# A change to a kernel

A Trainium2 kernel in Tile. Each change is traced through the code before it is run; then its result is given, and at the end why.

## The inputs

From the reference program:

~~~python
D_MODEL = 1024
BATCH = 1
SEQ = 1024
DEPTH = 1
SWA_Q_HEADS = 8
SWA_KV_HEADS = 2
SWA_GROUP = SWA_Q_HEADS // SWA_KV_HEADS
FOX_HEADS = 8
HEAD_DIM = D_MODEL // (SWA_Q_HEADS + FOX_HEADS)
D_SWA = SWA_Q_HEADS * HEAD_DIM
D_SWA_KV = SWA_KV_HEADS * HEAD_DIM
D_FOX = FOX_HEADS * HEAD_DIM
D_MIX = D_SWA + D_FOX
WINDOW = 128
BLOCK = 128
D_FF = 2816
MACARON = 0.5
ALPHA = (2.0 * DEPTH) ** 0.25
BETA = (8.0 * DEPTH) ** -0.25
LN_EPS = 1e-5
RMS_EPS = 1e-6
N_MODS = 9
IN_SPLITS = (D_SWA, D_SWA_KV, D_SWA_KV, D_FOX, D_FOX, D_FOX, FOX_HEADS)
D_IN = D_SWA + 2 * D_SWA_KV + 3 * D_FOX + FOX_HEADS
kernel_name = "hymba_swa_sink_fox_macaron_deepnorm_adaln"
_drawn_inputs = setup_inputs
def setup_inputs(seed: int = 0) -> dict:
    key = jax.random.key(seed)
    ks = jax.random.split(key, 32)
    f32 = jnp.float32
    L, D = DEPTH, D_MODEL
    nrm = lambda k, shape: jax.random.normal(k, shape, f32)
    x = nrm(ks[0], (BATCH, SEQ, D))
    c = nrm(ks[1], (BATCH, D))
    w_ada = nrm(ks[2], (L, D, N_MODS * D)) * (0.5 * D ** -0.5)
    b_ada = nrm(ks[3], (L, N_MODS * D)) * 0.01
    ffn1_w_gate = nrm(ks[4], (L, D, D_FF)) * D ** -0.5
    ffn1_w_up = nrm(ks[5], (L, D, D_FF)) * D ** -0.5
    ffn1_w_down = nrm(ks[6], (L, D_FF, D)) * (BETA * D_FF ** -0.5)
    w_q_a = nrm(ks[7], (L, D, D_SWA)) * D ** -0.5
    w_k_a = nrm(ks[8], (L, D, D_SWA_KV)) * D ** -0.5
    w_v_a = nrm(ks[9], (L, D, D_SWA_KV)) * (BETA * D ** -0.5)
    w_q_b = nrm(ks[10], (L, D, D_FOX)) * D ** -0.5
    w_k_b = nrm(ks[11], (L, D, D_FOX)) * D ** -0.5
    w_v_b = nrm(ks[12], (L, D, D_FOX)) * (BETA * D ** -0.5)
    w_f = nrm(ks[13], (L, D, FOX_HEADS)) * D ** -0.5
    w_in = jnp.concatenate([w_q_a, w_k_a, w_v_a, w_q_b, w_k_b, w_v_b, w_f], axis=-1)
    b_forget = 2.0 + 0.5 * nrm(ks[14], (L, FOX_HEADS))
    swa_sinks = 0.5 * nrm(ks[15], (L, SWA_Q_HEADS))
    grp_gain = 1.0 + 0.02 * nrm(ks[16], (L, D_MIX))
    w_out = nrm(ks[17], (L, D_MIX, D)) * (BETA * D_MIX ** -0.5)
    ffn2_w_gate = nrm(ks[18], (L, D, D_FF)) * D ** -0.5
    ffn2_w_up = nrm(ks[19], (L, D, D_FF)) * D ** -0.5
    ffn2_w_down = nrm(ks[20], (L, D_FF, D)) * (BETA * D_FF ** -0.5)
    ln1_g = 1.0 + 0.02 * nrm(ks[21], (L, D))
    ln1_b = 0.02 * nrm(ks[22], (L, D))
    ln2_g = 1.0 + 0.02 * nrm(ks[23], (L, D))
    ln2_b = 0.02 * nrm(ks[24], (L, D))
    ln3_g = 1.0 + 0.02 * nrm(ks[25], (L, D))
    ln3_b = 0.02 * nrm(ks[26], (L, D))
    return {"x": x, "c": c, "w_ada": w_ada, "b_ada": b_ada,
            "ffn1_w_gate": ffn1_w_gate, "ffn1_w_up": ffn1_w_up, "ffn1_w_down": ffn1_w_down,
            "w_in": w_in, "b_forget": b_forget, "swa_sinks": swa_sinks,
            "grp_gain": grp_gain, "w_out": w_out,
            "ffn2_w_gate": ffn2_w_gate, "ffn2_w_up": ffn2_w_up, "ffn2_w_down": ffn2_w_down,
            "ln1_g": ln1_g, "ln1_b": ln1_b, "ln2_g": ln2_g, "ln2_b": ln2_b,
            "ln3_g": ln3_g, "ln3_b": ln3_b}
def setup_inputs(seed=0):
    import zlib
    import numpy as np
    out = dict(_drawn_inputs(seed))
    spreads = {}
    factors = {'b_ada': 4.163,
     'swa_sinks': 6.107,
     'grp_gain': 16.62,
     'ln2_g': 2.862,
     'ln2_b': 2.816,
     'ln3_g': 7.774,
     'ln3_b': 7.832}
    for name, (base, spread) in spreads.items():
        noise = np.random.default_rng([zlib.crc32(name.encode()), seed]).standard_normal(out[name].shape)
        drawn = base * np.exp(spread * noise) if base else spread * noise
        out[name] = __import__('jax').numpy.asarray(drawn.astype(out[name].dtype))
    for name, factor in factors.items():
        out[name] = (out[name] * factor).astype(out[name].dtype)
    return out
~~~

## The kernel

This version passes the check below. Parts that the changes do not touch are left out, as marked.

~~~python
import math
import concourse.bass as bass
import concourse.tile as tile
from concourse import mybir
from concourse._compat import with_exitstack
F32 = mybir.dt.float32
F32R = mybir.dt.float32r
AF = mybir.ActivationFunctionType
ALU = mybir.AluOpType
PSUM = bass.MemoryType.PSUM
DRAM = bass.MemoryType.DRAM
P = 128
D = 1024
S = 1024
HT = 512
KD = D // P
NT = S // P
DFF = 2816
NF = DFF // P
NG = NF // 2
HD = 64
NH = 8
ALPHA = 2.0 ** 0.25
LN_EPS = 1e-5
RMS_EPS = 1e-6
BIG = 1e30
QS = 1.0 / math.sqrt(HD)
NV1 = 5 * HD
NV2 = 5 * HD + NH
TAIL = 2
LOOK = 1
SECOND = 3
EARLY = 3
RATIO = 1.25
RATIO2 = 0.3
KEEP = 8
RING = dict(h=(14, 8192), z=(4, 4096), q=(4, 4096), w=(6, 4096), u=(6, 2048), t=(7, 2048), b=(2, 4096))
BANK = dict(mm=3, o=1, y=2, tp=2)
@with_exitstack
def layer_kernel(ctx, tc, xT, x, c, adaT, adab, wg1, wu1, wd1, wqk, wv1, wv2, bf, sinks,
                 gain, wout, wg2, wu2, wd2, lnrow, lncol, consts, albias, out):
    nc = tc.nc
    V, A, G, T, DMA = nc.vector, nc.scalar, nc.gpsimd, nc.tensor, nc.sync
    sb = ctx.enter_context(tc.tile_pool(name="sb", bufs=1))
    ps = ctx.enter_context(tc.tile_pool(name="ps", bufs=1, space=PSUM))
    dr = ctx.enter_context(tc.tile_pool(name="dr", bufs=1, space=DRAM))
    uid = [0]
    def mk(pool, shape, dt, tag, bufs):
        uid[0] += 1
        return pool.tile(shape, dt, tag=tag, name=f"{tag}_{uid[0]}", bufs=bufs)
    def st(tag, shape, dt=F32):
        assert 4 * math.prod(shape[1:]) <= RING[tag][1], (tag, shape)
        return mk(sb, shape, dt, tag, RING[tag][0])
    def const(shape, name, dt=F32):
        return sb.tile(shape, dt, tag=name, name=name, bufs=1)
    def small(shape, tag, bufs=2):
        return mk(sb, shape, F32, "s_" + tag, bufs)
    def psum(tag):
        return mk(ps, [P, HT], F32, tag, BANK[tag])
    def dram(shape, name, dt=F32):
        return dr.tile(shape, dt, tag=name, name=name, bufs=1)
# ... lines 62 to 64 left out
    ones = const([P, P], "ones")
    nhalf = const([P, 8], "nhalf")
    bcol = const([P, 72], "bcol")
    modc = const([P, 72], "modc")
    lnc = const([P, 6, KD], "lnc")
    gaincol = const([P, KD], "gaincol")
    bfb = const([P, NH], "bfb")
    sinkb = const([P, NH], "sinkb")
    nsink = const([P, NH], "nsink")
    def mod(m):
        return modc[:, m * KD:(m + 1) * KD]
    def mod_b(m):
        return bcol[:, m * KD:(m + 1) * KD]
    def split(hi, lo, src):
        A.copy(hi, src)
        V.tensor_tensor(lo, src, hi.bitcast(F32), ALU.subtract)
    def mm3(o, lh, ll, rh, rl, start, stop, more=False):
        T.matmul(o, lh, rh, start=start, stop=False, skip_group_check=more)
        T.matmul(o, lh, rl, start=False, stop=False, skip_group_check=more)
        T.matmul(o, ll, rh, start=False, stop=stop, skip_group_check=more)
    def halves(t):
        return [t[:, :HT], t[:, HT:]]
    def htiles():
        return [st("h", [P, 4, HT], F32R) for _ in range(2)]
    silu = st("b", [P, D])
    def ada_mul(w, j):
        m = j // KD
        s = 0.125 if m in (2, 8) else 0.5
        V.tensor_tensor_reduce(w, w, silu, scale=s, scalar=bcol[:, j:j + 1], op0=ALU.mult,
                               op1=ALU.add, accum_out=modc[:, j:j + 1])
    def ada_block(m, d):
        j = m * KD + d
        w = st("q", [P, D])
        DMA.dma_start(w, adaT[j * P:(j + 1) * P, :])
        ada_mul(w, j)
    gate_row = dram([3, KD, P], "gate_row")
    def gate_store(i, m):
        pt = psum("tp")
        T.transpose(pt[:KD, :P], mod(m), ident)
        r = small([32, P], "row", 1)[:KD]
        A.copy(r, pt[:KD, :P])
        DMA.dma_start(gate_row[i], r)
    def gate_load(i):
        g = st("b", [P, D])
        DMA.dma_start(g, gate_row[i].rearrange("a b -> (a b)").partition_broadcast(P))
        return g
    def rows2(i, scale=None, ring="h"):
        rr = [st("b", [P, D]) for _ in range(2)] if ring == "b" else [st("h", [P, 2, D])]
        rr = rr if ring == "b" else [rr[0][:, q] for q in range(2)]
        for q in range(2):
            DMA.dma_start(rr[q], lnrow[i + q].partition_broadcast(P))
            if scale is not None:
                A.mul(rr[q], rr[q], scale)
        return rr
    begun_stats = {}
    def ln_early(k, src):
        begun_stats[k] = small([P, 2, 6], "bn2", 4)
        V.bn_stats(begun_stats[k][:, 1], src[:, HT:])
# ... lines 123 to 135 left out
    def ln_norm(src, k=None):
        mv, rs = ln_stats(src, k)
        V.tensor_scalar(src, src, mv[:, 0:1], rs, op0=ALU.subtract, op1=ALU.mult)
    def fold_mod(i, msh, msc, name):
        scc = const([P, KD], name + "_sc")
        shc = const([P, KD], name + "_sh")
        V.tensor_tensor(scc, lnc[:, 2 * i], mod(msc), ALU.mult)
        V.tensor_tensor(shc, lnc[:, 2 * i + 1], mod(msc), ALU.mult)
        V.tensor_tensor(shc, shc, mod(msh), ALU.add)
        return scc, shc
    def ht_chunk(zn, m, d, dst):
        pt = psum("tp")
        for k in range(4):
            T.transpose(pt[:, k * P:(k + 1) * P], zn[k][:, d * P:(d + 1) * P], ident)
        A.activation(dst, pt, AF.Identity, bias=m[1][:, d:d + 1], scale=m[0][:, d:d + 1])
    ANAMES = ("A11", "S1", "A12", "A22", "S2", "S3", "S4")
    aT = [dram([7, NG, P, HT], f"aT{i}") for i in range(2)]
    def a_store(ai, g, a):
        def store(n, src, eng=DMA):
            i = ANAMES.index(n)
            eng.dma_start(aT[ai][i:i + 2, g].rearrange("q p c -> p q c"), src.rearrange("p (q c) -> p q c", q=2))
        (a11, a21), (a12, a22) = halves(a[0]), halves(a[1])
        s = st("b", [P, S])
        s4 = st("t", [P, HT])
        s2, s3 = halves(s)
        V.tensor_tensor(s3, a11, a21, ALU.subtract)
        V.tensor_tensor(a21, a21, a22, ALU.add)
# ... lines 163 to 167 left out
        DMA.dma_start(aT[ai][6, g], s4)
    def t_sum(n, hd, ops, d, eng):
        b11, b12 = halves(hd[d])
        b21, b22 = halves(hd[d + 4])
        if n == "T1":
            t = b11
            eng.tensor_tensor(t, b12, b11, ALU.subtract)
        elif n == "T2":
            t = st("t", [P, HT])
            eng.tensor_tensor(t, b22, b11, ALU.subtract)
        elif n == "T3":
            t = b12
            eng.tensor_tensor(t, b22, b12, ALU.subtract)
        else:
            t = b21
            eng.tensor_tensor(t, b21, ops["sT2", d], ALU.subtract)
        ops["s" + n, d] = t
    def t_split(n, ops, d):
        if n not in ops:
            ops[n] = htiles()
        split(ops[n][0][:, d], ops[n][1][:, d], ops["s" + n, d])
    ORDER = (1, 6, 2, 5, 7, 3, 4)
    ORDER0 = (6, 5, 3, 7, 4)
    def w_ops(w, c, order=ORDER):
        r = {}
        for i in range(2 if 6 in order else 1):
            for k in range(2):
                t = st("u", [P, 4 * P])
                DMA.dma_start(t, w[c + i, :, 4 * k:4 * k + 4, :].rearrange("p a b -> p (a b)"))
                r[i, k] = t
        res = {}
        def put(name, src):
            o = st("w", [P, 2, 4 * P], F32R)
            split(o[:, 0], o[:, 1], src)
            res[name] = o
        src = {1: r[0, 0], 2: r[0, 1], 3: r[0, 1], 4: r.get((1, 1)), 7: r.get((1, 0))}
        for i in order:
            if i in (5, 6) and 5 not in src:
                s1, s2 = st("t", [P, 4 * P]), st("t", [P, 4 * P])
                V.tensor_tensor(s1, r[1, 0], r[1, 1], ALU.add)
                V.tensor_tensor(s2, s1, r[0, 0], ALU.subtract)
                src[5], src[6] = s1, s2
            if i == 7:
                V.tensor_tensor(r[1, 0], r[0, 0], r[1, 0], ALU.subtract)
            if i == 3:
                V.tensor_tensor(r[0, 1], r[0, 1], s2, ALU.subtract)
            put(i, src[i])
        return res
    BOP = {1: "B11", 2: "B21", 3: "B22", 4: "T4", 5: "T1", 6: "T2", 7: "T3"}
    BANKS = "y mm y o mm y mm".split()
    def product(i, wo, ops, bank):
        p = psum(bank)
        w, (bh, bl) = wo[i], ops[BOP[i]]
        for d in range(4):
            ds = slice(d * P, (d + 1) * P)
            mm3(p, w[:, 0, ds], w[:, 1, ds], bh[:, d], bl[:, d], d == 0, d == 3)
        return p
    beside = []
    class Seven:
        def __init__(self, ops, use):
            self.ops, self.use, self.n, self.wo = ops, use, 0, {}
        def run(self, order, hold=None):
            for i in order:
                p = product(i, self.wo, self.ops, BANKS[self.n])
                self.n += 1
                mark = None
                if i == 1:
                    self.p1, self.c11 = halves(st("b", [P, S])) if hold == "b" else [st("t", [P, HT])] * 2
                    if hold == "t":
                        self.c11 = st("t", [P, HT])
                    A.copy(self.p1, p)
                elif i == 2:
                    mark = V.tensor_tensor(self.c11, p, self.p1, ALU.add)
                    if not hold:
                        self.use(0, 0, self.c11)
                elif i == 6:
                    self.u2 = st("t", [P, HT])
                    mark = V.tensor_tensor(self.u2, p, self.p1, ALU.add)
                elif i == 5:
                    self.u4 = st("t", [P, HT])
                    mark = V.tensor_tensor(self.u4, p, self.u2, ALU.add)
                elif i == 7:
                    t = st("t", [P, HT])
                    V.tensor_tensor(t, p, self.u4, ALU.add)
                    mark = V.tensor_tensor(self.u2, p, self.u2, ALU.add)
                    self.use(1, 1, t)
                elif i == 3:
                    t = self.u4 if self.c11 is self.p1 else st("t", [P, HT])
                    mark = V.tensor_tensor(t, p, self.u4, ALU.add)
                    self.use(0, 1, t)
                else:
                    mark = V.tensor_tensor(self.u2, p, self.u2, ALU.add)
                    self.use(1, 0, self.u2)
                if beside and mark is not None:
                    beside[0](mark.ins)
    def gu_pair(ops):
        a = []
        def use_gate(j, hf, t):
            if not a:
                a.extend(st("z", [P, S]) for _ in range(2))
            s = halves(a[j])[hf]
            A.activation(s, t, AF.Tanh, scale=0.5)
            V.scalar_tensor_tensor(s, s, 1.0, t, op0=ALU.add, op1=ALU.mult)
        def use_up(j, hf, t):
            s = halves(a[j])[hf]
            V.tensor_tensor(s, s, t, ALU.mult)
        return a, Seven(ops, use_gate), Seven(ops, use_up)
    def gate_up(wg, wu, ops, ai, g0, wo, a=None, begun=()):
        ahead = list(begun)
        def order_of(s):
            return ORDER0 if s.n else ORDER
        def go(s):
            if s.n:
                s.use(0, 0, s.c11)
            s.run(order_of(s))
        for g in range(g0, NG):
            prev = a
            a, sg, su = ahead.pop(0) if ahead else gu_pair(ops)
            sg.wo.update(wo)
            su.wo.update(w_ops(wu, 2 * g, order_of(su)))
            go(sg)
            if prev:
                a_store(ai, g - 1, prev)
            wo = w_ops(wg, 2 * g + 2, order_of(ahead[0][1]) if ahead else ORDER) if g + 1 < NG else None
            go(su)
        a_store(ai, NG - 1, a)
    DOWN = (("A11", "B11"), ("A12", "B21"), ("S2", "T2"), ("S1", "T1"), ("S4", "B22"), ("S3", "T3"), ("A22", "T4"))
    PBANKS = {0: "tp tp y y", 1: "mm mm mm o", 5: "mm mm mm o"}
    AHEAD = 6
    def down(ai, wd, gate, alpha, load, steps_a, tail=TAIL, early=None):
        cols = [slice(0, HT), slice(HT, D)]
        raw = {}
        mixed = {}
        def home(kind, g):
            if g < 8:
                if g % 4 == 0:
                    raw[kind, g // 4] = st("h", [P, 4, HT])
# ... lines 305 to 314 left out
        def weight(kind, g):
            if kind in ("B11", "B21"):
                return home(kind, g)
            b11, b21, b22, b12 = (raw.get((k, 0, g)) for k in ("B11", "B21", "B22", "B12"))
            if kind == "T2":
                V.tensor_tensor(b11, b12, b11, ALU.subtract)
                t = st("t", [P, HT])
                V.tensor_tensor(t, b22, b11, ALU.subtract)
                V.tensor_tensor(b21, b21, t, ALU.subtract)
                return t
            if kind == "T1":
                V.tensor_tensor(b12, b22, b12, ALU.subtract)
            return {"T1": b11, "B22": b22, "T3": b12, "T4": b21}[kind]
        def operands(an, bn, g, ring):
            if ring == "h":
                t = st("h", [P, 2, 2, HT], F32R)
                a, w = t[:, 0], t[:, 1]
            else:
                a, w = (st(q, [P, 2, HT], F32R) for q in (ring[0], ring[-1]))
            r = st("u", [P, HT])
            DMA.dma_start(r, aT[ai][ANAMES.index(an), g])
            split(a[:, 0], a[:, 1], r)
            split(w[:, 0], w[:, 1], weight(bn, g))
            return a, w
        def stash():
            return st("h", [P, 4, HT])
        def add_to(xt, k, n, s, src=None):
            y = xt[k][:, cols[n]]
            V.tensor_tensor(s, s if src is None else src, gate[:, cols[n]], ALU.mult)
            V.scalar_tensor_tensor(y, y, alpha, s, op0=ALU.mult, op1=ALU.add)
        def ring(i, g):
            if i < 4:
                return "zw"
            return "h" if (g >= NG - tail if i == 6 else i > 4 and g % 2 == 0) else "w"
        plan = [(i, g) for i in range(7) for g in range(NG)]
        made = []
        def get(i, g):
            while len(made) < min(i * NG + g + 1 + (LOOK if i < 5 else 3), len(plan)):
                j, h = plan[len(made)]
                if len(made) >= AHEAD and coming:
                    home(*coming.pop(0))
                made.append(operands(*DOWN[j], h, ring(j, h)))
            return made[i * NG + g]
        todo = []
        xs = []
        sets = {}
        def pop():
            if todo:
                for f in todo.pop(0):
                    f()
        for i in range(7):
            if i in PBANKS:
                sets[i in (1, 5)] = [psum(q) for q in PBANKS[i].split()]
            banks = sets[i in (1, 5, 6)]
            more = i not in PBANKS
            def mul(a, w, g, k):
                mm3(banks[k], a[:, 0, k * P:(k + 1) * P], a[:, 1, k * P:(k + 1) * P], w[:, 0], w[:, 1],
                    g == 0 and not more, g == NG - 1, more)
            tl = tail if i == 6 else 1
            for g in range(NG - tl):
# ... lines 375 to 377 left out
                if i in (0, 4) and 2 <= g < 6:
                    if g == 2:
                        xs.append([])
                    xs[-1].append(load(i // 4, g - 2))
                pop()
            aw = [get(i, g) for g in range(NG - tl, NG)]
# ... lines 384 to 391 left out
            for k in range(4):
# ... lines 393 to 403 left out
                elif i == 6:
                    for _ in range(3):
                        pop()
                    s = xs[1][k][:, cols[0]]
                    V.tensor_tensor(b, b, gate[:, cols[0]], ALU.mult)
                    V.tensor_tensor(s, s, b, ALU.add)
            if i == 1:
                todo = [[lambda k=k: add_to(xs[0], k, 0, c[:, k])] for k in range(4)]
            elif i == 4:
                todo = [[lambda k=k, b=banks[k]: add_to(xs[0], k, 1, c[:, k], b)] for k in range(4)] + steps_a(xs[0])
            elif i == 5:
                def second(k):
                    V.tensor_tensor(u4[:, k], u4[:, k], p7[:, k], ALU.add)
                    add_to(xs[1], k, 1, u4[:, k])
                    if early:
                        early(k, xs[1][k])
                z = [[lambda k=k: second(k)] for k in range(4)]
                z += [[lambda k=k: add_to(xs[1], k, 0, u[:, k])] for k in range(4)]
                for j in range(8):
                    if j < len(todo):
                        todo[j] = z[j] + todo[j]
                    else:
                        todo.append(z[j])
        while todo:
            pop()
        return xs[1]
    for n in range(2):
        cs = slice(n * HT, (n + 1) * HT)
        DMA.dma_start(silu[:, cs], c[0, cs].partition_broadcast(P))
        th = st("t", [P, HT])
        A.activation(th, silu[:, cs], AF.Tanh, scale=0.5)
        V.scalar_tensor_tensor(silu[:, cs], th, 1.0, silu[:, cs], op0=ALU.add, op1=ALU.mult)
    DMA.dma_start(bcol, adab)
    for m in (1, 4, 7, 2, 5, 8):
        V.tensor_scalar(mod_b(m), mod_b(m), 1.0, 0.25 if m in (2, 8) else 1.0, op0=ALU.add, op1=ALU.mult)
    def weight_std(w, c, tag):
        res = []
        full = None if tag == "t" else [st(tag, [P, KD, P], F32R) for _ in range(2)]
        def load(k):
            r = st("u", [P, 4, P])
            DMA.dma_start(r, w[c, :, 4 * k:4 * k + 4, :])
            if full:
                hi, lo = (f[:, 4 * k:4 * k + 4] for f in full)
            else:
                hi, lo = (st(tag, [P, 4, P], F32R) for _ in range(2))
            split(hi, lo, r)
            res.extend((hi[:, d], lo[:, d]) for d in range(4))
        return res, load
    def weight_all(w, c, tag):
        res, load = weight_std(w, c, tag)
        load(0)
        load(1)
        return res
    def start_ffn1():
        ops = {}
        hd = []
        blk = {}
        w0 = w1 = None
        p0 = [[psum("mm"), psum("mm")], [psum("mm"), psum("o")]]
        p1 = [[psum("y"), psum("y")], [psum("tp"), psum("tp")]]
        ada = {}
        def fetch(d):
            if d < KD:
                ada[d] = st("h", [P, 2, D])
                for m in range(2):
                    j = m * KD + d
                    DMA.dma_start(ada[d][:, m], adaT[j * P:(j + 1) * P, :])
                hd.append(st("z" if d < 4 else "q", [P, S]))
                DMA.dma_start(hd[d], xT[d * P:(d + 1) * P, :])
        def modulation(d):
            if d < KD:
                for m in range(2):
                    ada_mul(ada[d][:, m], m * KD + d)
        fetch(0)
        modulation(0)
        for d in range(KD):
            t = hd[d]
            if d:
                fetch(d + 1)
            if d in (0, SECOND):
                if d == 0:
                    w0 = [weight_std(wg1, 0, "w"), weight_std(wu1, 0, "w")]
                for _, load in w0:
                    load(d > 0)
            if d == 0:
                fetch(1)
            A.activation(t, t, AF.Identity, bias=modc[:, d:d + 1], scale=modc[:, KD + d:KD + d + 1])
            if d % 4 == 0:
                for hf in range(2):
                    blk[d // 4, hf] = htiles()
            for hf in range(2):
                hi, lo = blk[d // 4, hf]
                split(hi[:, d % 4], lo[:, d % 4], halves(t)[hf])
            if d in (0, SECOND):
                if d == 0:
                    w1 = [weight_std(wg1, 1, "w"), weight_std(wu1, 1, "t")]
                for _, load in w1:
                    load(d > 0)
            modulation(d + 1)
            for w, p in ((w0, p0), (w1, p1)):
                for q in range(2):
                    for hf in range(2):
                        hi, lo = blk[d // 4, hf]
                        mm3(p[q][hf], *w[q][0][d], hi[:, d % 4], lo[:, d % 4], d == 0, d == KD - 1)
            if d >= 4:
                for n in ("T1", "T2", "T3", "T4"):
                    t_sum(n, hd, ops, d - 4, V)
                for n in ("T1", "T2"):
                    t_split(n, ops, d - 4)
        ops["B11"], ops["B21"], ops["B22"] = blk[0, 0], blk[1, 0], blk[1, 1]
        a = []
        for j, p in enumerate((p0, p1)):
            a.append(st("z", [P, S]))
            for hf in range(2):
                t = halves(a[j])[hf]
                A.activation(t, p[0][hf], AF.Tanh, scale=0.5)
                V.scalar_tensor_tensor(t, t, 1.0, p[0][hf], op0=ALU.add, op1=ALU.mult)
                V.tensor_tensor(t, t, p[1][hf], ALU.mult)
        wo = w_ops(wg1, 2)
        for n in ("T3", "T4"):
            for d in range(4):
                t_split(n, ops, d)
        return ops, wo, a
    ops1, wo1, a1 = start_ffn1()
    DMA.dma_start(ident, consts[0])
    DMA.dma_start(upper, consts[1])
    DMA.dma_start(cmask, consts[2])
    DMA.dma_start(lnc, lncol)
    DMA.dma_start(gaincol, gain)
    DMA.dma_start(bfb, bf[0].partition_broadcast(P))
    DMA.dma_start(sinkb, sinks[0].partition_broadcast(P))
    V.memset(ones, 1.0)
    V.memset(nhalf, -0.5)
    V.tensor_scalar(nsink, sinkb, -1.0, None, op0=ALU.mult)
    rest = [(m, d) for m in range(2, 9) for d in range(KD)]
    rows_due = []
    pace = [0, 0]
    def more_ada(after, every):
        pace[0] += every
        if pace[0] < 120:
            return
        pace[0] -= 120
        while rows_due:
            gate_store(*rows_due.pop(0))
        if rest:
            m, d = rest.pop(0)
            with tc.issue_after(after):
                ada_block(m, d)
            if d == KD - 1 and m in (2, 5, 8):
                rows_due.append(((2, 5, 8).index(m), m))
    def last_rows():
        while rows_due:
            gate_store(*rows_due.pop(0))
    beside.append(lambda ins: more_ada(ins, 57))
    gate_up(wg1, wu1, ops1, 0, 1, wo1, a1)
    beside.clear()
    last_rows()
    xpark = [dram([S, D], f"xpark{i}") for i in range(2)]
    def tok(t):
        return slice(t * P, (t + 1) * P)
    def load_x1(hf, k):
        zt = st("qz"[hf], [P, D])
        DMA.dma_start(zt, x[tok(hf * 4 + k), :])
        return zt
    def affine(zt, rows):
        V.tensor_tensor(zt, zt, rows[0], ALU.mult)
        V.tensor_tensor(zt, zt, rows[1], ALU.add)
    def park_zn(zt, hf, k, rows, park):
        affine(zt[k], rows)
        DMA.dma_start(park[tok(hf * 4 + k), :], zt[k])
    def ln_steps(zt, hf, m, dst, split_to, park=None):
        def norm(k):
            ln_norm(zt[k], k if hf else None)
            if park is not None:
                DMA.dma_start(park[tok(hf * 4 + k), :], zt[k])
        def chunk(d):
            t = dst(d)
            ht_chunk(zt, m, d, t)
            split_to(d, t)
        return [lambda k=k: norm(k) for k in range(4)] + [lambda d=d: chunk(d) for d in range(KD)]
    def run_all(steps):
        for s in steps:
            s()
    h2 = {0: [], 1: []}
    def h2_split(hf):
        def f(d, t):
            if d % 4 == 0:
                h2[hf].append(htiles())
            hi, lo = h2[hf][d // 4]
            if d % 2:
                A.copy(hi[:, d % 4], t)
            else:
                V.tensor_copy(hi[:, d % 4], t)
            V.tensor_tensor(lo[:, d % 4], t, hi[:, d % 4].bitcast(F32), ALU.subtract)
        return f
    def h2c(hf, d):
        hi, lo = h2[hf][d // 4]
        return hi[:, d % 4], lo[:, d % 4]
    def t_tile(d):
        return st("t", [P, HT])
    mod2 = fold_mod(0, 3, 4, "m2")
    xa = []
    def steps1(z):
        xa.extend(z)
        s = ln_steps(z, 0, mod2, t_tile, h2_split(0))
        return [[f] for f in s[:4]] + [[]] * 3 + [[f] for f in s[4:]]
    xb = down(0, wd1, gate_load(0), ALPHA, load_x1,
              steps1, early=ln_early)
    vd = dram([10, P, NT, P], "vd")
    fz = const([P, NT, NH], "fz")
    def wv_load(src, ncol):
        r = []
        def load(d0, nk):
            w = st("h", [P, 2, nk, ncol], F32R)
            for k in range(nk):
                s = st("u", [P, ncol])
                DMA.dma_start(s, src[:, d0 + k, :])
                A.copy(w[:, 0, k], s)
                V.tensor_tensor(w[:, 1, k], s, w[:, 0, k].bitcast(F32), ALU.subtract)
                r.append((w[:, 0, k], w[:, 1, k]))
        return r, [lambda a=a: load(*a) for a in ((0, 3), (3, 3), (6, 2))]
    wva, load_a = wv_load(wv1, NV1)
    wvb, load_b = wv_load(wv2, NV2)
# ... lines 627 to 631 left out
    for hf in range(2):
        for pz, (w, ncol) in enumerate(((wva, NV1), (wvb, NV2))):
            for k in range(4):
                t = hf * 4 + k
                p = psum("y" if hf + pz == 0 and k < 2 else "mm")
                for d in range(KD):
                    hi, lo = h2c(hf, d)
                    mm3(p[:, :ncol], hi[:, k * P:(k + 1) * P], lo[:, k * P:(k + 1) * P],
                        w[d][0], w[d][1], d == 0, d == KD - 1)
                vs = st("w", [P, 5, P], F32R)
# ... lines 642 to 652 left out
    def flat(t):
        return t.rearrange("p a b -> p (a b)")
    V.scalar_tensor_tensor(fa, fz, -1.0, fz, op0=ALU.mult, op1=ALU.max)
    A.activation(fa, fa, AF.Exp, scale=-1.0)
    V.tensor_scalar(fw, fa, 1.0, None, op0=ALU.add)
    A.activation(fl, fw, AF.Ln)
    V.scalar_tensor_tensor(fa, fw, -1.0, fa, op0=ALU.add, op1=ALU.subtract)
    V.reciprocal(fw, fw)
    V.tensor_tensor(fa, fa, fw, ALU.mult)
    V.tensor_tensor(fl, fl, fa, ALU.subtract)
    V.tensor_scalar(fz, fz, 0.0, None, op0=ALU.min)
    V.tensor_tensor(fl, fz, fl, ALU.subtract)
    pc = psum("tp")
    T.matmul(pc[:, :64], upper, flat(fl), start=True, stop=True)
    V.tensor_copy(flat(fw), pc[:, :64])
    pc = psum("tp")
    T.matmul(pc[:, :64], ones, flat(fl), start=True, stop=True)
    V.tensor_copy(flat(fz), pc[:, :64])
    fo = st("t", [P, NH, NT])
    V.tensor_copy(fo[:, :, 0], fw[:, 0])
    for t in range(1, NT):
        V.tensor_tensor(fo[:, :, t], fw[:, t], fz[:, t - 1], ALU.add)
        if t + 1 < NT:
            V.tensor_tensor(fz[:, t], fz[:, t], fz[:, t - 1], ALU.add)
    pc = psum("tp")
    T.transpose(pc[:64, :P], flat(fo), ident)
    cum_sb = st("t", [64, P])
# ... lines 680 to 707 left out
    def q_stack(ci, e, tag):
        s = st(tag, [P, S], F32R)
        for q in range(2):
            DMA.dma_start(s[q * HD:(q + 1) * HD].bitcast(F32), qkd[ci][q, e * HD:(e + 1) * HD, :])
        return s
    def k_stack(ci, e, tag):
        r = []
        for q in range(2):
            s = st(tag, [P, S], F32R)
            for i in range(2):
                DMA.dma_start(s[i * HD:(i + 1) * HD].bitcast(F32), qkd[ci][q, e * HD:(e + 1) * HD, :])
            r.append(s)
        return r
    def v_load(h0):
        v = st("h", [P, 2, NT, P], F32R)
        for e in range(2):
            DMA.dma_start(v[:, e].bitcast(F32), vd[h0 + e])
        return v
    rd_d = [dram([n, NT, P], f"rd{i}") for i, n in enumerate((4, 4, 2, 2, 2, 2))]
    ond = [dram([P, S], f"ond{i}") for i in range(8)]
    def recip_rows(den, n, dst):
        V.reciprocal(den, den)
        pt = psum("tp")
        T.transpose(pt[:n, :P], den, ident)
        r = small([32, P], "row", 1)[:n]
        A.copy(r, pt[:n, :P])
        DMA.dma_start(dst.rearrange("a b c -> (a b) c"), r)
    def normalise(on, src, ssq, rt):
        for e in range(2):
            DMA.dma_start(rt[e * HD:(e + 1) * HD, :],
                          src[e].rearrange("a b -> (a b)").partition_broadcast(HD))
        V.tensor_tensor(on, on, rt, ALU.mult)
        A.activation(rt, on, AF.Square)
        V.tensor_tensor(ssq, ssq, rt, ALU.add)
    def grp_rstd(ssq, name):
        r = const([P, NT], name)
        pt = psum("tp")
        for t in range(NT):
            T.matmul(pt[:, t:t + 1], ssq[:, tok(t)], ones[:, :1], start=True, stop=True)
        V.tensor_scalar(r, pt[:, :NT], 1.0 / 512, RMS_EPS, op0=ALU.mult, op1=ALU.add)
        G.tensor_tensor(r, r, nhalf[:, :NT], ALU.pow)
        return r
    def half_rows(e):
        return slice(e * HD, (e + 1) * HD), slice((1 - e) * HD, (2 - e) * HD)
# ... lines 752 to 754 left out
    credit = [0.0]
    def load_o(pair, src=None):
        o = st("h", [P, 2, S], F32R)
        if src is None:
            for n in range(2):
                r = st("u", [P, HT])
                DMA.dma_start(r, ond[pair][:, n * HT:(n + 1) * HT])
                split(o[:, 0, n * HT:(n + 1) * HT], o[:, 1, n * HT:(n + 1) * HT], r)
        else:
            split(o[:, 0], o[:, 1], src)
        return o
    def out_w(k, n):
        cs = slice(n * HT, (n + 1) * HT)
        r = st("u", [P, HT])
        DMA.dma_start(r, wout[k * P:(k + 1) * P, cs])
        V.scalar_tensor_tensor(r, r, gaincol[:, k:k + 1], late_c["g"][:, cs], op0=ALU.mult, op1=ALU.mult)
        w = st("w", [P, 2, HT], F32R)
        split(w[:, 0], w[:, 1], r)
        return w
    z2 = []
    def out_unit(os, ws, rst, t, zs):
        p = psum("y")
        for j in range(4):
            mm3(p, os[j][:, 0, tok(t)], os[j][:, 1, tok(t)], ws[j][:, 0], ws[j][:, 1], j == 0, j == 3)
        V.scalar_tensor_tensor(zs, p, rst[:, t:t + 1], zs, op0=ALU.mult, op1=ALU.add)
    def fill(cost):
        credit[0] += cost * RATIO
        while filler and credit[0] >= filler[0][0]:
            c, f = filler.pop(0)
            credit[0] -= c * (1.0 if c > 3 else RATIO / RATIO2)
            f()
    def due(n):
        while projected[0] < n:
            filler.pop(0)[1]()
    projected = [0]
    def add_proj():
        parts = []
        def run(k):
            if not k:
                parts.extend(proj())
            parts[k]()
            projected[0] += k
        filler.extend([(5.1, lambda: run(0)), (5.1, lambda: run(1))])
    def out_init():
        late_c["r"] = grp_rstd(ssq_a, "rA")
        late_c["g"] = gate_load(1)
    def add_out(n):
        ws = []
        def run(t):
            if not t:
                ws.extend(out_w(k, n) for k in range(4))
            if n and t >= NT - KEEP:
                out_unit(oa, ws, late_c["r"], t, z2[t][:, HT:])
                return
            zs = st("u", [P, HT])
            DMA.dma_start(zs, xpark[0][tok(t), n * HT:(n + 1) * HT])
            out_unit(oa, ws, late_c["r"], t, zs)
            DMA.dma_start(zpark[tok(t), n * HT:(n + 1) * HT], zs)
        filler.extend((2.6, lambda t=t: run(t)) for t in range(NT))
    swa = {}
    def swa_init(g):
        r = "zq"[g]
        ks = k_stack(4, g, r)
        qs = [q_stack(2 * g + hh // 2, hh % 2, ("zzqq", "zzzz")[g][hh]) for hh in range(4)]
        ab = st("b", [P, 4, 256])
        DMA.dma_start(ab, albias[4 * g:4 * g + 4].rearrange("h p k -> p h k"))
        swa[g] = dict(ks=ks, qs=qs, ab=ab, mneg=small([P, 4, NT], "mneg"), den=small([P, 4, NT], "den4"))
# ... lines 822 to 852 left out
        on = d["on"]
# ... lines 854 to 874 left out
    def swa_finish(g):
        d = swa[g]
        mneg, den, on = d["mneg"], d["den"], d["on"]
# ... lines 878 to 881 left out
        recip_rows(flat(den), 4 * NT, rd_d[g])
        def rest():
            rt = st("h", [P, 2, S])
            for pp in range(2):
                normalise(on[:, pp], rd_d[g][2 * pp:2 * pp + 2], ssq_a, rt[:, pp])
                DMA.dma_start(ond[2 * g + pp], on[:, pp])
        later.append(rest)
    fox = {}
    def fox_init(pr, e):
        ring = "zq"[e]
        if e == 0:
            fox[pr] = dict(den=small([P, 2, NT], "den2"))
        d = fox[pr]
        d["ks", e] = k_stack(9 + pr, e, ring)
        cb = d["cb", e] = st(ring, [P, S])
        DMA.dma_start(cb, cum_d[2 * pr + e].rearrange("a b -> (a b)").partition_broadcast(P))
        d["qs", e] = q_stack(5 + pr, e, ring)
    def fox_scores(pr, e, q0):
        def strip(i):
# ... lines 901 to 912 left out
            L = (i + 1) * P
# ... lines 914 to 954 left out
            def muls():
                T.matmul(po[:, c0:], vt, ph[:, c0:], start=j == 0, stop=False)
                T.matmul(po[:, c0:], vt, pl[:, c0:], start=False, stop=j == q0 + 3)
# ... lines 958 to 968 left out
    def fox_finish(pr):
        d = fox[pr]
        on, rt = d["on"][:, 0], d["on"][:, 1]
        recip_rows(flat(d["den"]), 2 * NT, rd_d[2 + pr])
        def rest():
            normalise(on, rd_d[2 + pr], ssq_b, rt)
            if pr < 3:
                DMA.dma_start(ond[4 + pr], on)
        later.append(rest)
    def mix(a, b):
        na, nb = len(a), len(b)
        r = sorted([((k + 0.5) / na, 0, f) for k, f in enumerate(a)] + [((k + 0.5) / nb, 1, f) for k, f in enumerate(b)],
                   key=lambda x: x[:2])
        for x in r:
            x[2]()
# ... lines 984 to 991 left out
    for k, (g, i) in enumerate(units):
        if k + 1 < len(units):
            if units[k + 1] == (1, 0):
                due(5)
# ... lines 996 to 1004 left out
    for pr in range(4):
        filler.insert(len(filler) - 7 + 2 * pr, (0.0, lambda pr=pr: oa.append(load_o(pr))))
    filler.insert(len(filler) - 1, (0.0, lambda: out_init()))
    add_out(0)
    add_out(1)
    kept = filler[len(filler) - KEEP:]
    del filler[len(filler) - KEEP:]
    credit[0] = 0.0
    units = [(pr, e, q0) for pr in range(4) for e in range(2) for q0 in (4, 0)]
# ... lines 1014 to 1018 left out
    for k, u in enumerate(units):
        nxt = []
        if k and k + 2 < len(units) and units[k + 2][2]:
            if not units[k + 2][1]:
                due(7 + 2 * units[k + 2][0])
            fox_init(*units[k + 2][:2])
        if k + 1 < len(units):
            nxt = fox_scores(*units[k + 1])
        if later:
# ... lines 1028 to 1035 left out
    for t in range(0, NT, 2):
        zz = st("h", [P, 2, D])
        for k in (t, t + 1):
            if k < NT - KEEP:
                DMA.dma_start(zz[:, k - t], zpark[tok(k), :])
            else:
                DMA.dma_start(zz[:, k - t, :HT], zpark[tok(k), :HT])
                DMA.dma_start(zz[:, k - t, HT:], xpark[0][tok(k), HT:])
            z2.append(zz[:, k - t])
    for c, f in kept:
        f()
    rB = grp_rstd(ssq_b, "rB")
    ob = [load_o(4 + pr) for pr in range(3)] + [load_o(7, on_last)]
    mod3 = fold_mod(1, 6, 7, "m3")
    hd = []
    ops2 = {}
    def h3_dst(hf):
        def f(d):
            if hf == 0:
                hd.append(st("z" if d < 4 else "q", [P, S]))
            return halves(hd[d])[hf]
        return f
    def h3_split(hf):
        def f(d, t):
            n = "B%d%d" % (d // 4 + 1, hf + 1)
            if n[2] == "2":
                return
            if d % 4 == 0:
                ops2[n] = htiles()
            split(ops2[n][0][:, d % 4], ops2[n][1][:, d % 4], t)
        return f
# ... lines 1067 to 1075 left out
    early = []
    begun = [gu_pair(ops2), gu_pair(ops2)]
    for s, w, g, ring in ((begun[0][1], wg2, 0, "b"), (begun[0][2], wu2, 0, "b"), (begun[1][1], wg2, 1, "t"))[:EARLY]:
        s.wo.update(w_ops(w, 2 * g, (1, 2)))
        early.append(lambda s=s, ring=ring: s.run((1, 2), ring))
    wo2 = w_ops(wg2, 0, ORDER0)
    steps = ln_steps(z2[4:], 1, mod3, h3_dst(1), h3_split(1), xpark[1])
    run_all(steps[:8])
    run_all(steps[8:])
    run_all(early)
    for d in range(4):
        for n in ("T1", "T2"):
            t_sum(n, hd, ops2, d, V)
        t_split("T2", ops2, d)
    for d in range(4):
        t_split("T1", ops2, d)
        t_sum("T4", hd, ops2, d, V)
    ops2["B22"] = htiles()
    for d in range(4):
        split(ops2["B22"][0][:, d], ops2["B22"][1][:, d], halves(hd[d + 4])[1])
        t_sum("T3", hd, ops2, d, V)
    for n in ("T3", "T4"):
        for d in range(4):
            t_split(n, ops2, d)
    beside.append(lambda ins: more_ada(ins, 10))
    gate_up(wg2, wu2, ops2, 1, 0, wo2, begun=begun)
    beside.clear()
    assert not rest
    last_rows()
    r2 = []
    def load_x2(hf, k):
        if not r2:
            r2.extend(rows2(2, ALPHA))
        zs = st("qz"[hf], [P, D])
        DMA.dma_start(zs, xpark[1][tok(hf * 4 + k), :])
        affine(zs, r2)
        return zs
    r3 = []
    def final_a(zt):
        sc = {}
        def stats(k):
            if not r3:
                r3.extend(rows2(4))
            nb, rs = small([P, 1], "nb", 4), small([P, 1], "rs", 4)
            s1, s2, nm, ve = (q[:, j:j + 1] for q in [small([P, 2, 6], "bn", 2)[:, 0]] for j in range(4))
            A.activation(zt[k], zt[k], AF.Identity, accum_out=s1)
            V.tensor_scalar(nm, s1, -1.0 / D, None, op0=ALU.mult)
            A.activation(st("b", [P, D]), zt[k], AF.Square, bias=nm, accum_out=s2)
            V.tensor_scalar(ve, s2, 1.0 / D, LN_EPS, op0=ALU.mult, op1=ALU.add)
            G.tensor_tensor(rs, ve, nhalf[:, :1], ALU.pow)
            V.tensor_tensor(nb, nm, rs, ALU.mult)
            sc[k] = rs, nb
        def apply(k):
            rs, nb = sc[k]
            for cs in (slice(0, HT), slice(HT, D)):
                y = zt[k][:, cs]
                A.activation(y, y, AF.Identity, bias=nb, scale=rs)
                V.tensor_tensor(y, y, r3[0][:, cs], ALU.mult)
                V.tensor_tensor(y, y, r3[1][:, cs], ALU.add)
            DMA.dma_start(out[tok(k), :], zt[k])
        return [[lambda k=k: stats(k)] for k in range(4)] + [[lambda k=k: apply(k)] for k in range(4)]
    def final_b(zt):
        sc = {}
        def apply(k):
            mv, rs = sc[k]
            for n in range(2):
                cs = slice(n * HT, (n + 1) * HT)
                y = zt[k][:, cs]
                if k in (0, 1, 2) and n == 0:
                    nb = small([P, 1], "nb", 4)
                    V.scalar_tensor_tensor(nb, mv[:, 0:1], -1.0, rs, op0=ALU.mult, op1=ALU.mult)
                    A.activation(y, y, AF.Identity, bias=nb, scale=rs)
                    V.tensor_tensor(y, y, r3[0][:, cs], ALU.mult)
                    V.tensor_tensor(y, y, r3[1][:, cs], ALU.add)
                    continue
                V.scalar_tensor_tensor(y, y, mv[:, 0:1], r3[0][:, cs], op0=ALU.subtract, op1=ALU.mult)
                V.scalar_tensor_tensor(y, y, rs, r3[1][:, cs], op0=ALU.mult, op1=ALU.add)
                if k == 3:
                    DMA.dma_start(out[tok(4 + k), cs], y)
            if k < 3:
                DMA.dma_start(out[tok(4 + k), :], zt[k])
        for k in range(4):
            sc[k] = ln_stats(zt[k], k)
        for k in range(4):
            apply(k)
    final_b(down(1, wd2, gate_load(2), 1.0, load_x2, final_a, 7, ln_early))
def _layout(inp):
    import numpy as np
    g = {k: np.asarray(v) for k, v in inp.items()}
    ca = np.ascontiguousarray
    def kxm(w):
        n = w.shape[1] // P
        return ca(w.reshape(KD, P, n, P).transpose(2, 1, 0, 3))
    def col(v):
        return ca(v.reshape(-1, P).T)
# ... lines 1171 to 1175 left out
    o["adaT"] = ca(g["w_ada"][0].T)
    o["adab"] = col(g["b_ada"][0])
    o["wg1"], o["wu1"], o["wd1"] = kxm(g["ffn1_w_gate"][0]), kxm(g["ffn1_w_up"][0]), ca(g["ffn1_w_down"][0])
    o["wqk"] = kxm(np.concatenate([w_in[:, 0:640], w_in[:, 768:1792]], axis=1))
    vb, va, f = w_in[:, 1792:2304], w_in[:, 640:768], w_in[:, 2304:2312]
# ... lines 1181 to 1184 left out
    o["wout"] = ca(g["w_out"][0])
    o["wg2"], o["wu2"], o["wd2"] = kxm(g["ffn2_w_gate"][0]), kxm(g["ffn2_w_up"][0]), ca(g["ffn2_w_down"][0])
    ln = [g[k][0] for k in ("ln1_g", "ln1_b", "ln2_g", "ln2_b", "ln3_g", "ln3_b")]
    o["lnrow"] = ca(np.stack(ln))
# ... lines 1189 to 1195 left out
    slopes = np.exp2(-np.arange(1, NH + 1, dtype=f32))
    bias = slopes[:, None, None] * dist.astype(f32)
    o["albias"] = ca(np.where((dist >= 0) & (dist < P), bias, f32(BIG)).astype(f32))
    return o
def kernel(**inputs):
    import concourse.bacc as _bacc
    from concourse.bass_utils import run_bass_kernel_spmd as _run
    arrays = _layout(inputs)
    nc = _bacc.Bacc("TRN2", target_bir_lowering=False, num_devices=1)
    args = [nc.dram_tensor("in_" + k, a.shape, mybir.dt.from_np(a.dtype), kind="ExternalInput").ap()
            for k, a in arrays.items()]
    args.append(nc.dram_tensor("out_0", (S, D), F32, kind="ExternalOutput").ap())
    with tile.TileContext(nc) as tc:
        layer_kernel(tc, *args)
    r = _run(nc, [{"in_" + k: a for k, a in arrays.items()}], core_ids=[0])
    return r.results[0]["out_0"].reshape(1, S, D)
~~~

## The check

Each version is built for the chip and then run in the instruction-level simulator with its race detector on. The run must end, and the outputs must be finite and agree with the reference within bounds. A version can fail by a data race, a semaphore race, a deadlock, NaN or inf, wrong values, a read of memory that it has not written, or a refusal by the build. The simulator fills memory that was never written with NaN and refuses most reads of bytes that still belong to an earlier tile. Tile gives a tile its slot at its first write; tiles of one tag take their slots in the order in which the code first writes them, while other ready work may be reordered; a deadlock over slots is found when the kernel is built.

## Change 1, to the kernel above

~~~diff
--- before.py
+++ after.py
@@ -86,11 +86,12 @@
         return [t[:, :HT], t[:, HT:]]
     def htiles():
         return [st("h", [P, 4, HT], F32R) for _ in range(2)]
-    silu = st("b", [P, D])
+    cond = [st("b", [P, D])]
+    silu = cond[0]
     def ada_mul(w, j):
         m = j // KD
         s = 0.125 if m in (2, 8) else 0.5
-        V.tensor_tensor_reduce(w, w, silu, scale=s, scalar=bcol[:, j:j + 1], op0=ALU.mult,
+        V.tensor_tensor_reduce(w, w, cond[-1], scale=s, scalar=bcol[:, j:j + 1], op0=ALU.mult,
                                op1=ALU.add, accum_out=modc[:, j:j + 1])
     def ada_block(m, d):
         j = m * KD + d
@@ -226,6 +227,16 @@
     class Seven:
         def __init__(self, ops, use):
             self.ops, self.use, self.n, self.wo = ops, use, 0, {}
+            self.done = False
+        def direct(self, w, blk):
+            self.done = True
+            for j in range(2):
+                for hf in range(2):
+                    p = psum(BANKS[2 * j + hf])
+                    for d in range(KD):
+                        hi, lo = blk[d // 4, hf]
+                        mm3(p, *w[j][d], hi[:, d % 4], lo[:, d % 4], d == 0, d == KD - 1)
+                    self.use(j, hf, p)
         def run(self, order, hold=None):
             for i in order:
                 p = product(i, self.wo, self.ops, BANKS[self.n])
@@ -277,6 +288,8 @@
         def order_of(s):
             return ORDER0 if s.n else ORDER
         def go(s):
+            if s.done:
+                return
             if s.n:
                 s.use(0, 0, s.c11)
             s.run(order_of(s))
@@ -429,13 +442,16 @@
         return xs[1]
     for n in range(2):
         cs = slice(n * HT, (n + 1) * HT)
-        DMA.dma_start(silu[:, cs], c[0, cs].partition_broadcast(P))
+        A.dma_start(silu[:, cs], c[0, cs].partition_broadcast(P))
+    A.dma_start(bcol, adab)
+    for n in range(2):
+        cs = slice(n * HT, (n + 1) * HT)
         th = st("t", [P, HT])
         A.activation(th, silu[:, cs], AF.Tanh, scale=0.5)
         V.scalar_tensor_tensor(silu[:, cs], th, 1.0, silu[:, cs], op0=ALU.add, op1=ALU.mult)
-    DMA.dma_start(bcol, adab)
-    for m in (1, 4, 7, 2, 5, 8):
+    def bias_ready(m):
         V.tensor_scalar(mod_b(m), mod_b(m), 1.0, 0.25 if m in (2, 8) else 1.0, op0=ALU.add, op1=ALU.mult)
+    bias_ready(1)
     def weight_std(w, c, tag):
         res = []
         full = None if tag == "t" else [st(tag, [P, KD, P], F32R) for _ in range(2)]
@@ -459,20 +475,20 @@
         hd = []
         blk = {}
         w0 = w1 = None
-        p0 = [[psum("mm"), psum("mm")], [psum("mm"), psum("o")]]
-        p1 = [[psum("y"), psum("y")], [psum("tp"), psum("tp")]]
+        p0 = [[psum("y"), psum("y")], [psum("tp"), psum("tp")]]
+        p1 = [[psum("mm"), psum("mm")], [psum("mm"), psum("o")]]
         ada = {}
         def fetch(d):
             if d < KD:
                 ada[d] = st("h", [P, 2, D])
-                for m in range(2):
+                for m in (1, 0):
                     j = m * KD + d
                     DMA.dma_start(ada[d][:, m], adaT[j * P:(j + 1) * P, :])
                 hd.append(st("z" if d < 4 else "q", [P, S]))
                 DMA.dma_start(hd[d], xT[d * P:(d + 1) * P, :])
         def modulation(d):
             if d < KD:
-                for m in range(2):
+                for m in (1, 0):
                     ada_mul(ada[d][:, m], m * KD + d)
         fetch(0)
         modulation(0)
@@ -487,11 +503,13 @@
                     load(d > 0)
             if d == 0:
                 fetch(1)
-            A.activation(t, t, AF.Identity, bias=modc[:, d:d + 1], scale=modc[:, KD + d:KD + d + 1])
             if d % 4 == 0:
                 for hf in range(2):
                     blk[d // 4, hf] = htiles()
             for hf in range(2):
+                if d == 0 or hf == 0:
+                    y = halves(t)[hf] if d == 0 else t
+                    A.activation(y, y, AF.Identity, bias=modc[:, d:d + 1], scale=modc[:, KD + d:KD + d + 1])
                 hi, lo = blk[d // 4, hf]
                 split(hi[:, d % 4], lo[:, d % 4], halves(t)[hf])
             if d in (0, SECOND):
@@ -501,16 +519,19 @@
                     load(d > 0)
             modulation(d + 1)
             for w, p in ((w0, p0), (w1, p1)):
-                for q in range(2):
-                    for hf in range(2):
+                for hf in range(2):
+                    for q in range(2):
                         hi, lo = blk[d // 4, hf]
                         mm3(p[q][hf], *w[q][0][d], hi[:, d % 4], lo[:, d % 4], d == 0, d == KD - 1)
             if d >= 4:
-                for n in ("T1", "T2", "T3", "T4"):
-                    t_sum(n, hd, ops, d - 4, V)
-                for n in ("T1", "T2"):
-                    t_split(n, ops, d - 4)
+                t_sum("T1", hd, ops, d - 4, V)
+                t_split("T1", ops, d - 4)
         ops["B11"], ops["B21"], ops["B22"] = blk[0, 0], blk[1, 0], blk[1, 1]
+        wd2 = [weight_all(wg1, c, "w") for c in (2, 3)]
+        for d in range(2):
+            t_sum("T2", hd, ops, d, V)
+            t_sum("T3", hd, ops, d, V)
+            t_split("T3", ops, d)
         a = []
         for j, p in enumerate((p0, p1)):
             a.append(st("z", [P, S]))
@@ -518,13 +539,22 @@
                 t = halves(a[j])[hf]
                 A.activation(t, p[0][hf], AF.Tanh, scale=0.5)
                 V.scalar_tensor_tensor(t, t, 1.0, p[0][hf], op0=ALU.add, op1=ALU.mult)
+            for hf in range(2):
+                t = halves(a[j])[hf]
                 V.tensor_tensor(t, t, p[1][hf], ALU.mult)
-        wo = w_ops(wg1, 2)
-        for n in ("T3", "T4"):
-            for d in range(4):
-                t_split(n, ops, d)
-        return ops, wo, a
-    ops1, wo1, a1 = start_ffn1()
+        for d in range(2, 4):
+            t_sum("T2", hd, ops, d, V)
+            t_sum("T3", hd, ops, d, V)
+            t_split("T3", ops, d)
+        for d in range(4):
+            t_split("T2", ops, d)
+            t_sum("T4", hd, ops, d, V)
+        pair = gu_pair(ops)
+        pair[1].direct(wd2, blk)
+        for d in range(4):
+            t_split("T4", ops, d)
+        return ops, a, pair
+    ops1, a1, pair1 = start_ffn1()
     DMA.dma_start(ident, consts[0])
     DMA.dma_start(upper, consts[1])
     DMA.dma_start(cmask, consts[2])
@@ -535,17 +565,19 @@
     V.memset(ones, 1.0)
     V.memset(nhalf, -0.5)
     V.tensor_scalar(nsink, sinkb, -1.0, None, op0=ALU.mult)
+    for m in (4, 7, 2, 5, 8):
+        bias_ready(m)
     rest = [(m, d) for m in range(2, 9) for d in range(KD)]
     rows_due = []
-    pace = [0, 0]
-    def more_ada(after, every):
+    pace = [-57 * 12, 0]
+    def more_ada(after, every, keep=0):
         pace[0] += every
         if pace[0] < 120:
             return
         pace[0] -= 120
         while rows_due:
             gate_store(*rows_due.pop(0))
-        if rest:
+        if len(rest) > keep:
             m, d = rest.pop(0)
             with tc.issue_after(after):
                 ada_block(m, d)
@@ -554,10 +586,13 @@
     def last_rows():
         while rows_due:
             gate_store(*rows_due.pop(0))
-    beside.append(lambda ins: more_ada(ins, 57))
-    gate_up(wg1, wu1, ops1, 0, 1, wo1, a1)
+    beside.append(lambda ins: more_ada(ins, 57, KD))
+    gate_up(wg1, wu1, ops1, 0, 1, {}, a1, [pair1])
     beside.clear()
     last_rows()
+    assert len(rest) == KD
+    silu_d = dram([D], "silu_d")
+    DMA.dma_start(silu_d, silu[0])
     xpark = [dram([S, D], f"xpark{i}") for i in range(2)]
     def tok(t):
         return slice(t * P, (t + 1) * P)
@@ -1097,7 +1132,9 @@
     for n in ("T3", "T4"):
         for d in range(4):
             t_split(n, ops2, d)
-    beside.append(lambda ins: more_ada(ins, 10))
+    cond.append(st("b", [P, D]))
+    DMA.dma_start(cond[-1], silu_d.partition_broadcast(P))
+    beside.append(lambda ins: more_ada(ins, 20))
     gate_up(wg2, wu2, ops2, 1, 0, wo2, begun=begun)
     beside.clear()
     assert not rest
~~~

### Trace

1. The hunks, in order.
- `cond = [st("b")]`: `ada_mul` now reads `cond[-1]`; tag "b", 2 slots.
- `Seven.done` and `direct`: 4 PSUM tiles from `BANKS[0..3]` = y, mm, y, o; read `w[j][d]`, `blk`.
- `go` returns early on `done`.
- `silu` and `bcol` loads move to `A.dma_start`; `bias_ready(1)` only.
- `p0`/`p1` swap banks; order m = 1, 0.
- Modulating activation split by halves at d == 0.
- `mm3` loop order; only T1 is formed inside the d loop.
- `wd2`: two `weight_all(.., "w")`, 4 tiles of tag "w"; T2, T3, T4 moved; tags "t", "h", "z".
- `bias_ready` for 4, 7, 2, 5, 8 later; `pace` starts at -684; `keep`.
- `gate_up` gets `{}` and `[pair1]`; `assert len(rest) == KD`; `silu_d` store.
- A second "b" tile reloaded from `silu_d`; pace 20.

2. New DMAs. ACT is a legal HWDGE issuer and neither load casts. `silu[0]` is one partition row of 1024 fp32 into a DRAM tile `[D]`; the reload broadcasts on the source side, which may repeat. Both go through tiles, so the store precedes the reload.

3. `bcol`. Before the constants block only m = 1, 0 are multiplied; m = 0 never had the +1, and `bias_ready(1)` stands before `fetch(0)`. Rows 4, 7, 2, 5, 8 are prepared before the first `more_ada`. Each listed m is prepared exactly once.

4. The activation. d = 0: each half is modulated before its own `split`. d = 1..7: `hf == 0` modulates all of `t`, `hf == 1` skips. One application per element.

5. Values of the T sums. T1 overwrites `b11` with b12-b11 at d = 4..7. T2 reads `b22` and that `b11`. T3 overwrites `b12` with b22-b12, after T1. T4 reads `b21` and `sT2`, and comes after T2 for every d. `direct` reads `blk`, the split copies, which the sums never touch.

6. `direct` and `gate_up`, g = 1. `wd2[j]` is gate chunk 2+j; `use(j, hf, p)` writes `halves(a[j])[hf]`. `su` runs `w_ops(wu, 2)`, chunks 2 and 3, which match. `sg.wo.update({})` is harmless since `go(sg)` returns. `use_gate` has one PSUM input per instruction: `s` is SBUF, `t` is PSUM. `wo` for g = 2 is `w_ops(wg, 4, ORDER)`, with `ahead` empty.

7. The count behind `assert len(rest) == KD`. A full `run` gives 6 marks (i = 1 has none). First FFN: `su` at g = 1 gives 6, g = 2..10 give 9 × 12 = 108, total 114. 114 × 57 - 684 = 5814; increments are below 120, so 5814 // 120 = 48 pops. 56 - 48 = 8 = KD. The 48th pop is (7, 7), needing a sum of 5760, reached at call 114 (113 calls give 5757). The rows for m = 2 and 5 are stored on the way. Second FFN: ORDER0 gives 5 marks; g = 0: 10, g = 1: 5 + 6, g = 2..10: 108, total 129. Leftover 54 + 129 × 20 = 2634, 21 firings, at least 8, so `assert not rest` holds and row 8 is stored.

8. Tag "t" (7 slots), first-write order: th ×2, then `w1` up weights, hi/lo at d = 0 and hi/lo at d = 3, read until the d = 7 matmuls. Then T2 ×4. At most 2 (second hi/lo pair) + 4 live, under 7. T2 tiles end at `t_split("T2")` and T4, which need "h" only.

9. Tag "h" (14 slots). `ada[d]` dies after `modulation(d)`. Long-lived: `blk` 8, T1 2, T3 2, T2 2 = 14. T4 needs two more. They free when `blk[0, 1]` dies, whose last reader is `direct` at hf = 1. Does `direct` depend on T4? Not through data. `t_split("T4")` is written after it, so only the "z" question remains.

10. Tag "z" (4 slots): `hd[0..3]`, then `a[0]`, `a[1]`, then the pair's two.
- `a[0]` needs `hd[0]` freed: last access `t_split("T3", 0)`, written before. `a[1]` likewise with d = 1.
- Pair tiles need `hd[2]`, `hd[3]`: freed by `t_split("T3")` at d = 2, 3, into the already held T3 tiles.
- T3's first write needs slots 11 and 12 of "h", free once `ada[7]` dies.
No cycle appears. "q": `hd[4..7]` live to `t_split("T4")`; the first `ada_block` waits on that and nothing earlier waits on it.

11. Tag "w" (6 slots): `w0` 4, `w1` gate 2, all read until d = 7. `wd2`'s 4 tiles wait for those matmuls, which do not need `wd2`. Then `w_ops(wu, 2)` puts 7 tiles: two fit, the rest wait for `direct`, which needs y (freed by `a[0]` reading `p0`), mm and o (freed by `a[1]` reading `p1`). Those reads need only step 10. Product 6 needs T2, product 4 needs T4, after `direct`. The chain resolves.

12. PSUM total stays mm 3 + o 1 + y 2 + tp 2 = 8 banks. Each `direct` group opens with `d == 0` on its own tile.

13. Tag "b" (2 slots). First FFN: `silu` holds one, `a_store`'s `s` cycles through the other. `silu` now dies at the `silu_d` store, so both slots serve `down` and attention. Second FFN order: the hold tile of begun[0] gate, that of begun[0] up, then `cond[1]`. Previously `silu` stayed live throughout, which seems to leave one slot for two holds, yet `s.use(0, 0, s.c11)` of the gate needs only `a`; the up hold waited for the gate's product 6 to read `p1`. Now both holds fit; `cond[1]` takes a slot after the gate hold dies at g = 0, and `a_store`'s `s` takes one after the up hold dies. The first `ada_block` fires at mark 4 (54 + 80 = 134), product 7 of the gate; the hold's readers, `use(0, 0)` and product 6, come earlier. `issue_after` holds the block's `ada_mul` behind the mark, never the reverse. `cond[1]` dies after 8 blocks, before `gate_load(2)`.

14. `rest` in the second FFN is m = 8 only, so `mod3` (6, 7) and `gate_load(1)` (5) are complete before use. `cond[-1]` is evaluated at trace time, and every m = 8 call follows the append. Lines of `a_store` and `down` are partly left out.

15. Every count matches its assert, each ring has a release that does not depend on its waiter, and the sums read the intended values. The riskiest new access is the first write of `ops["T4"]` into a full "h" ring, closed by `pair[1].direct(wd2, blk)` standing before it and releasing `blk[0, 1]`. The remaining risk is a slot cycle from reordering or a refusal of the one-row store. The forecast is a pass.

Verdict before the run: it passes the check (chance of passing: 66 in 100).

### Result

The version passed the check. It also gave the right result on a Trainium2 chip.

## Why change 1 passed

A near version deadlocked:

~~~text
DeadlockException: Deadlock detected!
Tile b_1072_6529 (needed by I-6530, InstDMACopy from kernel.py::850) is waiting for a slot of tag 'b' of pool 'sb' (bufs=2); all of that tag's slots are held by b_1065_6509, b_1_75.
Tile mm_1079_6561 (needed by I-6562, InstMatmult from kernel.py::868) is waiting for a slot of tag 'mm' of pool 'ps' (bufs=3); all of that tag's slots are held by mm_1076_6534, mm_1077_6543, mm_1078_6552.
Tile z_1167_7009 (needed by I-7010, InstDMACopy from kernel.py::741) is waiting for a slot of tag 'z' of pool 'sb' (bufs=4); all of that tag's slots are held by z_1066_6511, z_1067_6514, z_1068_6517, z_1069_6520.
[cut]
~~~

From that version to this one:

~~~diff
--- before.py
+++ after.py
@@ -87,9 +87,10 @@
     def htiles():
         return [st("h", [P, 4, HT], F32R) for _ in range(2)]
-    silu = st("b", [P, D])
+    cond = [st("b", [P, D])]
+    silu = cond[0]
     def ada_mul(w, j):
         m = j // KD
         s = 0.125 if m in (2, 8) else 0.5
-        V.tensor_tensor_reduce(w, w, silu, scale=s, scalar=bcol[:, j:j + 1], op0=ALU.mult,
+        V.tensor_tensor_reduce(w, w, cond[-1], scale=s, scalar=bcol[:, j:j + 1], op0=ALU.mult,
                                op1=ALU.add, accum_out=modc[:, j:j + 1])
     def ada_block(m, d):
@@ -443,6 +444,7 @@
         cs = slice(n * HT, (n + 1) * HT)
         A.dma_start(silu[:, cs], c[0, cs].partition_broadcast(P))
-        if n:
-            A.dma_start(bcol, adab)
+    A.dma_start(bcol, adab)
+    for n in range(2):
+        cs = slice(n * HT, (n + 1) * HT)
         th = st("t", [P, HT])
         A.activation(th, silu[:, cs], AF.Tanh, scale=0.5)
@@ -569,5 +571,5 @@
     rows_due = []
     pace = [-57 * 12, 0]
-    def more_ada(after, every):
+    def more_ada(after, every, keep=0):
         pace[0] += every
         if pace[0] < 120:
@@ -576,5 +578,5 @@
         while rows_due:
             gate_store(*rows_due.pop(0))
-        if rest:
+        if len(rest) > keep:
             m, d = rest.pop(0)
             with tc.issue_after(after):
@@ -585,8 +587,11 @@
         while rows_due:
             gate_store(*rows_due.pop(0))
-    beside.append(lambda ins: more_ada(ins, 57))
+    beside.append(lambda ins: more_ada(ins, 57, KD))
     gate_up(wg1, wu1, ops1, 0, 1, {}, a1, [pair1])
     beside.clear()
     last_rows()
+    assert len(rest) == KD
+    silu_d = dram([D], "silu_d")
+    DMA.dma_start(silu_d, silu[0])
     xpark = [dram([S, D], f"xpark{i}") for i in range(2)]
     def tok(t):
@@ -1128,4 +1133,6 @@
         for d in range(4):
             t_split(n, ops2, d)
+    cond.append(st("b", [P, D]))
+    DMA.dma_start(cond[-1], silu_d.partition_broadcast(P))
     beside.append(lambda ins: more_ada(ins, 20))
     gate_up(wg2, wu2, ops2, 1, 0, wo2, begun=begun)
~~~

The tightest place is tag "b", with 2 slots. A tile keeps its slot until its last access has finished; the message shows the holders.

In the old kernel the first FFN gave 120 marks, and 120 × 57 / 120 = 57 firings covered all 56 blocks, so `silu` died there. With `pace = [-57 * 12, 0]` and one gate done by `direct`, 114 marks give 5814 // 120 = 48 pops. The 8 blocks of m = 8 move to the second FFN.

In the near version `ada_mul` still read `silu`, so the tile lived through attention. The message names it as the holder `b_1_75`, the first tile numbered by `mk`. `b_1072` follows four "z" tiles, 1066 to 1069, which fits `ab = st("b", [P, 4, 256])` in `swa_init`, so it is likely that load. The other holder, `b_1065`, is likely made in left-out lines. The "mm" and "z" waits likely follow from the missing `ab`. The build found the cycle, so no program existed.

Here `DMA.dma_start(silu_d, silu[0])` is the last access of `silu`, which frees the slot before attention. `cond.append(st("b", [P, D]))` and the reload give m = 8 its own tile through `cond[-1]`. That tile takes the slot of the gate hold, whose readers precede the first firing at mark 4.

The trace in hindsight. Step 13 decided it: "`silu` now dies at the `silu_d` store". Step 7's counts (114, 48, 129, 21) hold.

Step 13 is false on the old kernel. "Previously `silu` stayed live throughout": 120 marks × 57 gave 57 firings for 56 blocks, so `silu` died in the first FFN. "the up hold waited for the gate's product 6": `silu` held no slot then.

Step 15 ranked the "h" ring riskiest; the near run failed on "b". Step 13's claim for `down` and attention rested on left-out lines. The result settles step 15's doubts on a slot cycle and on the one-row store.

To carry over. When a change of pacing moves a tile's last reader into a later phase, recount the firings before and after the change. Then check that every phase in between still has enough slots of that tag, or that a store and reload ends the tile's life early.
